# A change to a kernel

A Trainium2 kernel in Tile. Each change is traced through the code before it is run; then its result is given, and at the end why.

## The inputs

From the reference program:

~~~python
D_MODEL = 1024
BATCH = 1
SEQ = 1024
DEPTH = 2
HEAD_DIM = 128
EPS = 1e-6
ROPE_THETA = 500000.0
ROT_DIM = HEAD_DIM // 4
N_MEM = 256
MEM_HEADS = 4
DIL_GROUPS = ((128, 1), (512, 4), (2048, 16))
A_HEADS = 4
POOL_SIZES = (2, 4, 8, 16)
POOL_CH = 128
CHUNK = 128
C_GROUPS = 8
C_CH = 128
A_WIDTH = A_HEADS * HEAD_DIM
B_WIDTH = len(POOL_SIZES) * POOL_CH
C_WIDTH = C_GROUPS * C_CH
M_WIDTH = MEM_HEADS * HEAD_DIM
EVEN_MIX = A_WIDTH + B_WIDTH + M_WIDTH
ODD_MIX = C_WIDTH + M_WIDTH
A_QK_WIDTH = 2 * len(DIL_GROUPS) * A_WIDTH
EVEN_IN = A_QK_WIDTH + A_WIDTH + B_WIDTH + M_WIDTH + EVEN_MIX
ODD_IN = 2 * C_WIDTH + M_WIDTH + ODD_MIX
N_EVEN = (DEPTH + 1) // 2
N_ODD = DEPTH // 2
kernel_name = "hybrid_dilated_pool_gmlp_trunk"
_first_inputs = setup_inputs
_narrow_inputs = setup_inputs
~~~

The reference program's inputs, by name, type and shape:

~~~text
x: float32 [1, 1024, 1024]
mem: float32 [1, 256, 1024]
positions: int32 [1, 1024]
g_mem: float32 [1024]
even_norm_g: float32 [1, 1024]
even_w_in: float32 [1, 1024, 6144]
even_w_pool: float32 [1, 4, 128, 128]
even_pool_scale: float32 [1, 512]
even_w_mem_kv: float32 [1, 1024, 1024]
even_w_out: float32 [1, 1536, 1024]
odd_norm_g: float32 [1, 1024]
odd_w_in: float32 [1, 1024, 4096]
odd_ln_g: float32 [1, 1024]
odd_ln_b: float32 [1, 1024]
odd_w_s: float32 [1, 8, 128, 128]
odd_b_s: float32 [1, 8, 128]
odd_w_mem_kv: float32 [1, 1024, 1024]
odd_w_out: float32 [1, 1536, 1024]
final_norm_g: float32 [1024]
~~~

## The kernel

This version passes the check below. Parts that the changes do not touch are left out, as marked.

~~~python
from contextlib import ExitStack
from itertools import chain
import concourse.bass as bass
import concourse.tile as tile
from concourse import mybir
from concourse._compat import with_exitstack
F32 = mybir.dt.float32
F32R = mybir.dt.float32r
BF = mybir.dt.bfloat16
I32 = mybir.dt.int32
AF = mybir.ActivationFunctionType
OP = mybir.AluOpType
AX = mybir.AxisListType
EPS = 1e-6
SCALE = 128.0 ** -0.5
NEG = -1e36
PI = 3.141592653589793
MAGIC = 12582912.0
BIG = MAGIC * 1024.0
INV2PI_DIGITS = 159154943091895335768883763372514362034459645740456448747667344
KMIN = -3.0e38
W2 = 10
UB = 4
OY = 16
# ... lines 25 to 31 stand in the diff
    out, at = [], 14
    for _ in range(n):
        q = int(x * 2 ** at)
        out.append(float(Fraction(q, 2 ** at)))
        x -= Fraction(q, 2 ** at)
        at += 12
    return out
@with_exitstack
def trunk(ctx, tc, A):
    nc = tc.nc
    PS = bass.MemoryType.PSUM
    V, S, G, T, D = nc.vector, nc.scalar, nc.gpsimd, nc.tensor, nc.sync
    def pool(name, side="left"):
        st = ExitStack()
        return st, st.enter_context(tc.tile_pool(name=name, bufs=1, side=side, reuse_waits="tile"))
    fix = ctx.enter_context(tc.tile_pool(name="fix", bufs=1))
    psum = ctx.enter_context(tc.tile_pool(name="psum", bufs=1, space=PS))
    dram = ctx.enter_context(tc.tile_pool(name="dram", bufs=1, space=bass.MemoryType.DRAM))
    def bank(tag):
        return psum.tile([128, 512], F32, name=tag, tag=tag, bufs=dict(pj=4, s=2, tr=1, pv=1)[tag])
    def dt(name, shape):
        return dram.tile(shape, F32, name=name)
    mkv_d = dt("mkv_d", [2, 128, 2, 1024])
    v_d = dt("v_d", [1024, 512])
    qk_d = dt("qk_d", [6, 4, 128, 1024])
    num_d = dt("num_d", [4, 2, 128, 1024])
    st1_d = dt("st1_d", [2, 4, 1024])
    st2_d = dt("st2_d", [2, 4, 1024])
# ... lines 60 to 65 left out
    def at(t, off, ap):
        return bass.AP(tensor=t.tensor, offset=t.offset + off, ap=ap)
    ident = fix.tile([128, 128], F32, name="ident")
# ... lines 69 to 75 left out
    fix_r = ctx.enter_context(tc.tile_pool(name="fix_r", bufs=1, side="right", reuse_waits="tile"))
# ... lines 77 to 86 left out
    def split(raw, hi, lo, e=V):
        S.activation(hi, raw, AF.Copy)
        e.tensor_tensor(lo, raw, hi.bitcast(F32), op=OP.subtract)
    def w2(raw, e=V):
        hi = fix.tile([128, 4, 128], F32R, name="wh", tag="w2", bufs=W2)
        lo = fix.tile([128, 4, 128], F32R, name="wl", tag="w2", bufs=W2)
# ... lines 93 to 106 left out
    def prep_steps(i):
# ... lines 108 to 115 left out
        s3 = t()
        V.tensor_tensor(s3, a11, a21, op=OP.subtract)
        yield
        o[7] = w2(s3)
        s1 = t()
        V.tensor_tensor(s1, a21, a22, op=OP.add)
        s2 = t()
        V.tensor_tensor(s2, s1, a11, op=OP.subtract)
        yield
        o[6] = w2(s2)
        yield
        o[4] = w2(a22)
        yield
        o[5] = w2(s1)
        s4 = t()
        V.tensor_tensor(s4, a12, s2, op=OP.subtract)
        yield
        o[2] = w2(a12)
        yield
        o[3] = w2(s4)
    WC = [8]
# ... lines 137 to 142 left out
    sub, add = OP.subtract, OP.add
    def out_pieces(l, w, h):
        for j in range(6):
            for c in range(2):
                src = [at(w, h[q][j] * 131072 + c * 256, [[1024, 128], [512, 2], [1, 256]]) for q in range(2)]
                dst = at(wt_d, ((l * 6 + j) * 128) * 2048 + c * 256, [[2048, 128], [512, 4], [1, 256]])
                yield src, dst, ((3, 3, 1, sub), (1, 1, 0, sub), (0, 3, 0, add), (2, 2, 0, sub))
    def v_pieces(w):
        for c in range(2):
            for q in range(4):
                src = [at(w, h * 524288 + c * 131072 + q * 256, [[1024, 128], [262144, 2], [1, 256]]) for h in range(2)]
                dst = at(ws_d, c * 524288 + q * 256, [[4096, 128], [1024, 4], [1, 256]])
                yield src, dst, ((3, 2, 3, add), (2, 0, 2, sub), (0, 3, 0, sub), (1, 1, 0, sub))
    def sums_of(p, pieces):
        prev = None
        for src, dst, f in chain(pieces, ((None, None, None),)):
# ... lines 159 to 162 left out
                    D.dma_start(t[:, 2 * q:2 * q + 2, :], src[q])
            yield
            if prev:
                tt, dd, ff = prev
                for n, (o, x, y, op) in enumerate(ff):
                    V.tensor_tensor(tt[:, o, :], tt[:, x, :], tt[:, y, :], op=op)
                    if n == 1:
                        yield
                D.dma_start(dd, tt)
# ... lines 172 to 177 stand in the diff
        assert seq[i][0] is src and seq[i][1] == idx
        for _ in prep_steps(i):
            pass
        o = ops.pop(i)
        nxt = prep_steps(i + 1)
        def step():
# ... lines 184 to 189 stand in the diff
        u = lambda nm: up[0].tile([128, 512], F32, name=nm, tag="u", bufs=UB)
# ... lines 191 to 196 stand in the diff
        a, b, e = bank("pj"), bank("pj"), bank("pj")
        prod(a, 1, B11, True)
        m1 = u("m1")
        S.activation(m1, a, AF.Copy)
        step()
        prod(b, 7, TX[1], True)
        m7 = u("m7")
        S.activation(m7, b, AF.Copy)
        step()
        prod(a, 6, TX[0], False)
        u2 = u("u2")
        V.tensor_tensor(u2, a, m7, op=OP.add)
        step()
        prod(e, 4, TX[2], True)
        d, f = dst(1, 0)
        V.tensor_tensor(d, f(e), f(u2), op=OP.add)
        step()
        prod(a, 5, T1, False)
        d, f = dst(1, 1)
        V.tensor_tensor(d, f(a), f(m7), op=OP.add)
        step()
        raw_pair(i + 2)
        prod(b, 2, B21, True)
        d, f = dst(0, 0)
        V.tensor_tensor(d, f(b), f(m1), op=OP.add)
        step()
        prod(a, 3, B22, False)
        d, f = dst(0, 1)
# ... lines 225 to 230 stand in the diff
        def dst(blk, half):
            if permuted:
                d = xs[blk].rearrange("p (r q) -> p r q", r=4)[:, :, half * 128:half * 128 + 128]
                return d, lambda t: t.rearrange("p (q r) -> p r q", r=4)
            return xs[blk][:, half * 512:(half + 1) * 512], lambda t: t
        pair(src, idx, dst)
        return xs
    def open_T(p):
        tt = {j: (p.tile([128, 4, 512], F32R, name=f"t{j}h"), p.tile([128, 4, 512], F32R, name=f"t{j}l")) for j in (1, 0, 2)}
        txs[0] = [tt[j] for j in range(3)]
    def make_T(p):
        w = lambda nm: p.tile([128, 512], F32, name=nm, tag="tt", bufs=6)
        B = lambda kh, th: [x[kh][:, :, th * 512:th * 512 + 512].bitcast(F32) for x in (hTh, hTl)]
        b11, b12, b21, b22 = B(0, 0), B(0, 1), B(1, 0), B(1, 1)
        sub, add = OP.subtract, OP.add
        t1s = []
        place = lambda k: split(t1s[k], hTh[0][:, k, 512:], hTl[0][:, k, 512:])
        for k in range(4):
# ... lines 249 to 253 left out
            t1s.append(t1)
# ... lines 255 to 260 left out
            for j, x in ((1, w12), (0, w22), (2, w21)):
                split(x, txs[0][j][0][:, k, :], txs[0][j][1][:, k, :])
        return place
    def make_T2(p):
        w = lambda nm: p.tile([128, 512], F32, name=nm, tag="tt", bufs=3)
        B = lambda kh, th: [x[kh][:, :, th * 512:th * 512 + 512].bitcast(F32) for x in (hTh, hTl)]
        b11, b12, b21, b22 = B(0, 0), B(0, 1), B(1, 0), B(1, 1)
        sub, add = OP.subtract, OP.add
        t2s = [p.tile([128, 512], F32, name="t2", tag="tk", bufs=4) for k in range(4)]
        for k in range(4):
# ... lines 271 to 275 left out
            split(w11, hTh[0][:, k, 512:], hTl[0][:, k, 512:])
            V.tensor_tensor(t2, t2, w11, op=sub)
            split(t2, txs[0][0][0][:, k, :], txs[0][0][1][:, k, :])
        yield
        for k in range(4):
# ... lines 281 to 283 left out
            split(w11, txs[0][1][0][:, k, :], txs[0][1][1][:, k, :])
        yield
        for k in range(4):
# ... lines 287 to 289 left out
            split(w21, txs[0][2][0][:, k, :], txs[0][2][1][:, k, :])
    def rms_rstd(p, x, junk):
        ss = p.tile([128, 1], F32, name="ss", tag="ss", bufs=4)
        S.activation(junk, x, AF.Square, accum_out=ss)
        rs = p.tile([128, 1], F32, name="rs", tag="rs", bufs=4)
        V.tensor_scalar(ss, ss, 1.0 / 1024.0, EPS, op0=OP.mult, op1=OP.add)
        G.tensor_tensor(rs, ss, nhalf[:, 0:1], op=OP.pow)
        return rs
    def rms_part(p, x, junk):
        ss = p.tile([128, 1], F32, name="sp", tag="sp", bufs=4)
        S.activation(junk, x, AF.Square, accum_out=ss)
        V.tensor_scalar(ss, ss, 1.0 / 1024.0, EPS, op0=OP.mult, op1=OP.add)
        return ss
    def rms_join(p, x, junk, part):
        ss = p.tile([128, 1], F32, name="ss", tag="ss", bufs=4)
        S.activation(junk, x, AF.Square, accum_out=ss)
        rs = p.tile([128, 1], F32, name="rs", tag="rs", bufs=4)
        V.scalar_tensor_tensor(ss, ss, 1.0 / 1024.0, part, op0=OP.mult, op1=OP.add)
        G.tensor_tensor(rs, ss, nhalf[:, 0:1], op=OP.pow)
        return rs
    def norm_T(*a):
        for _ in norm_steps(*a):
            pass
    def norm_steps(p, x, gb, hT_hi, hT_lo, t, part=None, h=None):
# ... lines 314 to 316 left out
        V.scalar_tensor_tensor(h, x, rs, gb, op0=OP.mult, op1=OP.mult)
        yield
        for kk in range(2):
            pt = bank("s" if kk == 0 else ("tr", "pv")[t % 2])
            for k in range(4):
                T.transpose(pt[:, k * 128:(k + 1) * 128], h[:, (kk * 4 + k) * 128:(kk * 4 + k + 1) * 128], ident)
# ... lines 323 to 325 left out
            S.activation(oh, p3, AF.Copy)
            V.tensor_tensor(ol, p3, oh.bitcast(F32), op=OP.subtract)
    def chunk(p, src, e=V):
# ... lines 329 to 333 left out
        lo = p.tile([128, 1024], F32R, name="wcl", tag="wc", bufs=WC[0])
        split(raw, hi, lo, e)
        return [[x[:, c * 512:(c + 1) * 512] for c in range(2)] for x in (hi, lo)]
    def tok512(ps, hi_src, lo_src, chunks, t):
        ts = slice(t * 128, (t + 1) * 128)
        for k in range(8):
            wh, wl = chunks[k // 2]
            c = k % 2
            hi, lo = hi_src[k // 4][:, k % 4, ts], lo_src[k // 4][:, k % 4, ts]
            T.matmul(ps, hi, wh[c], start=(k == 0), stop=False)
            T.matmul(ps, hi, wl[c], start=False, stop=False)
# ... lines 345 to 391 stand in the diff
               [(1, 0, 2), (1, 1, 2), (2, 0, 2), (2, 1, 2)],
               [(0, 0, 2), (0, 1, 2), (0, 0, 3), (0, 1, 3)],
               [(1, 0, 3), (1, 1, 3), (2, 0, 3), (2, 1, 3)]]
    B23 = [0, 2, 3, 5]
    B1 = [(1, 0), (1, 2), (4, 0), (4, 2)]
    qkp = []
    for b in batches:
# ... lines 399 to 405 stand in the diff
    for n, i in A1B:
        plan(A["we"], (base[n] + i, base[n] + i + 1))
    for i in (0, 2):
        plan(A["wo"], (8 + i, 9 + i))
        plan(A["wo"], (20 + i, 21 + i))
    for g in range(0, 8, 2):
        plan(A["wo"], (g, g + 1))
        plan(A["wo"], (12 + g, 13 + g))
    WC[0] = 4
    s0, p0 = pool("p0")
    sx, xn = pool("xn", "right")
    sm, pm = pool("pm", "right")
# ... lines 418 to 421 left out
    for t in range(2):
        m = xn.tile([128, 1024], F32, name="xt", tag="xt", bufs=3)
        D.dma_start(m, A["mem"][t * 128:(t + 1) * 128, :])
        mem_t.append(m)
        if t == 0:
            D.dma_start(gb, bcast(A["g_mem"], 1024))
            D.dma_start(ident, A["ident"])
# ... lines 429 to 436 left out
    def m_w(raw):
        o = []
        for c in range(2):
            hi = p0.tile([128, 4, 128], F32R, name="mwh", tag="mw", bufs=MW)
            lo = p0.tile([128, 4, 128], F32R, name="mwl", tag="mw", bufs=MW)
            f = "p k c -> p (k c)"
            split(raw[:, c * 512:(c + 1) * 512], hi.rearrange(f), lo.rearrange(f))
            o.append((hi, lo))
# ... lines 445 to 448 left out
    def rope_angles():
        C = inv2pi_pieces(5)
        sw = [fix.tile([128, 512], F32, name="sw", tag="sw", bufs=3) for _ in range(3)]
# ... lines 452 to 464 left out
        V.tensor_tensor(a2, ang, a1f, op=OP.subtract)
        V.tensor_scalar(fr, a1f, C[4], None, op0=OP.mult)
# ... lines 467 to 482 left out
        S.activation(sn, fr, AF.Sin, scale=2 * PI)
        V.tensor_scalar(tt, fr, -1.0, None, op0=OP.mult)
        V.tensor_tensor(tt, tt, fr, op=OP.max)
        S.activation(cs, tt, AF.Sin, scale=-2 * PI, bias=halfpi)
    def mem_kv(l):
        for h in range(4):
            o = m_w(m_raw(A["kv1k" if l == 0 else "kv2k"][h]))
            ps = bank("pj")
            for k in range(8):
                hi, lo = o[k // 4]
# ... lines 493 to 532 left out
    for _ in prep_steps(0):
# ... lines 534 to 541 left out
    def rope_tables():
        sn, cs = sncs[:, 0, :], sncs[:, 1, :]
        for kind, src, dst, dstB in (("c", cs, Ct, CtB), ("s", sn, St, StB)):
            ex = pq.tile([128, 8, 4, 2, 16], F32, name="ex", tag="rope", bufs=3)
            s3 = src.rearrange("p (t f) -> p t f", t=8)
# ... lines 547 to 560 left out
        for dst, dstB in ((Ct, CtB), (St, StB)):
            V.tensor_copy(dstB.rearrange("p (r q) -> p r q", r=4), dst.rearrange("p (q r) -> p r q", r=4))
            yield
    def project_batch(bi, between=None):
        bo = batches[bi][0][0] != 0
        tiles = []
        for half in range(2):
            if half and between:
                side[0] = between()
            tiles += pair_tiles(pq, A["we"], qkp[bi * 2 + half], "X", 6, permuted=bo)
        g = pq.tile([128, 1024], F32, name="rg", tag="rope", bufs=3)
        for i, x in enumerate(tiles):
            D.dma_start(g[i * 32:(i + 1) * 32, :], x[96:128, :])
            D.dma_start(qk_d[bi, i, 0:96, :], x[0:96, :])
        return rotate(bi, g, CtB if bo else Ct, StB if bo else St)
    def rotate(bi, g, C, S_):
        w = pq.tile([128, 1024], F32, name="rw", tag="rope", bufs=3)
        yield
        yield
        V.stream_shuffle(w, g, [(i + 16) % 32 for i in range(32)])
        yield
        V.tensor_tensor(g, g, C, op=OP.mult)
        yield
        V.tensor_tensor(w, w, S_, op=OP.mult)
        yield
        V.tensor_tensor(g, g, w, op=OP.add)
        for i in range(4):
            D.dma_start(qk_d[bi, i, 96:128, :], g[i * 32:(i + 1) * 32, :])
    sums = sums_of(pq, chain(v_pieces(A["wov"]), out_pieces(0, A["woute"], H1)))
    for bi in range(6):
        side[1] = project_batch(bi, rope_tables if bi == 0 else None)
        if bi == 0:
            for _ in side[0]:
                pass
        side[0] = sums
    for x in side:
        for _ in x:
            pass
    sq.close()
    sb, pb = pool("pb")
    sat, pat = pool("pat", "right")
    msk = pat.tile([128, 768], BF, name="msk")
    D.dma_start(msk, A["mask23"])
    msk1 = pat.tile([128, 256], BF, name="msk1")
    D.dma_start(msk1, A["mask1"])
    icnt = pat.tile([128, 4, 16], F32, name="icnt")
    D.dma_start(icnt, A["icnt"])
    def softmax_tile(P, sl, mask, st, i):
        V.tensor_tensor_reduce(out=P, in0=sl, in1=mask, scale=1.0, scalar=KMIN, op0=OP.add, op1=OP.max,
                               accum_out=st[:, 0, i:i + 1])
        nm = pat.tile([128, 1], F32, name="nm", tag="nm", bufs=4)
        V.tensor_scalar(nm, st[:, 0, i:i + 1], -SCALE, None, op0=OP.mult)
        S.activation(P, P, AF.Exp, bias=nm, scale=SCALE, accum_out=st[:, 1, i:i + 1])
    def stats_out(st, d, h):
        tr = bank("tr")
        T.transpose(tr[:16, :128], st.rearrange("p a b -> p (a b)"), ident)
        row = pat.tile([16, 128], F32, name="row", tag="row", bufs=1)
        V.tensor_copy(row, tr[:16, :128])
# ... lines 619 to 708 stand in the diff
        t = p.tile([128, 1024], F32, name="gt", tag=tag, bufs=bufs)
        S.activation(t, z, AF.Tanh, scale=0.5)
        V.scalar_tensor_tensor(t, t, 1.0, z, op0=OP.add, op1=OP.mult)
        return t
    def y_out(p, l, r, o, z):
        t = gate(p, z, "t", 2)
        V.scalar_tensor_tensor(o, o, 0.5, t, op0=OP.mult, op1=OP.mult)
        D.dma_start(y_d[l][r], o)
# ... lines 717 to 725 stand in the diff
        c = pat.tile([16, 1024], F32, name="cw", tag="sl", bufs=2)
        r1 = c[:, :256].rearrange("p (a t) -> p a t", a=2)
        r2 = c[:, 256:512].rearrange("p (a r q) -> p a r q", a=2, r=4)
        w = c[:, 512:].rearrange("p (b r q) -> p b r q", b=4, r=4)
        D.dma_start(r1, at(st1_d, h0 * 1024, [[128, 16], [4096, 2], [1, 128]]))
        for a in range(2):
# ... lines 732 to 800 stand in the diff
        lo = p.tile([128, 512], F32R, name=tag + "l", tag=tag, bufs=n)
        split(src, hi, lo)
        return hi, lo
    def half_raw(src):
        raw = fix.tile([128, 1024], F32, name="raw", tag="raw", bufs=3)
        D.dma_start(raw[:, :512], src)
        return raw[:, :512]
    def out_first(p, w, h):
        return [to_ops(p, "ow", OW, half_raw(w[h[0][j], :, :512])) for j in range(6)]
    def out_proj(l, w, pw, first, h, x_src, g, sink, ahead=None):
# ... lines 811 to 813 left out
        y4 = [fix.tile([128, 4, 1024], F32, name="y4", tag="hT", bufs=4) for _ in range(3)]
# ... lines 815 to 817 left out
        sub, add = OP.subtract, OP.add
# ... lines 819 to 822 left out
        def prep(p, j):
            if p == 1:
                return yop(half_raw(yd[h[0][j], :, 512:])), first[j]
            if p == 7:
                D.dma_start(yt[j], yd[h[0][j]])
                s3 = fix.tile([128, 512], F32, name="sw", tag="sw", bufs=3)
                V.tensor_tensor(s3, q11[j], q21[j], op=sub)
                return yop(s3), wop(wsum(j, 3))
# ... lines 831 to 843 left out
        def mm(ps, i, op, start, stop):
            (yh, yl), (wh, wl) = op
            c = slice(i * 128, i * 128 + 128)
            T.matmul(ps, yh[:, c], wh, start=start, stop=False, skip_group_check=True)
            T.matmul(ps, yh[:, c], wl, start=False, stop=False, skip_group_check=True)
            T.matmul(ps, yl[:, c], wh, start=False, stop=stop, skip_group_check=True)
        a = [bank("pj") for _ in range(4)]
# ... lines 851 to 856 left out
        lo, hi = slice(0, 512), slice(512, 1024)
        order = (1, 7, 6, 2, 5, 4, 3)
        into = {1: ((0, lo),), 7: ((4, hi), (4, lo)), 6: ((4, lo),), 2: ((0, lo),), 5: ((4, hi),), 4: ((4, lo),)}
        ops = [prep(1, j) for j in range(6)]
        pf = gb = None
        for n, p in enumerate(order):
            b = a if p in (1, 6, 5, 3) else [bank(k) for k in ("s", "s", "tr", "pv")]
            nxt = []
            if p == 3:
                if ahead:
                    ahead()
                parts = [rms_part(pf, x[i][:, lo], m_tmp()) for i in range(4)]
                for i in range(4):
# ... lines 870 to 872 left out
                    late.append(sink(pf, gb, 4 + i, x[i], parts[i]))
                    next(late[-1], None)
                    for g_ in (late[i], late[4] if i == 2 else None):
                        for _ in g_ or ():
                            pass
                break
            for j in range(6):
                nxt.append(prep(order[n + 1], j))
# ... lines 881 to 893 left out
            if p == 4:
                late = [sink(pf, gb, i, x[4 + i], None) for i in range(4)]
                for g_ in late:
                    next(g_, None)
            ops = nxt
        sf.close()
        sxo.close()
        so.close()
# ... lines 902 to 908 stand in the diff
        D.dma_start(x1_d[t * 128:(t + 1) * 128, :], x)
        h = fix.tile([128, 1024], F32, name="raw", tag="raw", bufs=3) if t > 4 else None
        yield from norm_steps(p, x, gb, hTh, hTl, t, part, h)
    HB[0] = 5
    v_first = []
    def v_op(src):
        hi = fix.tile([128, 512], F32R, name="wvh", tag="w2", bufs=W2)
        lo = fix.tile([128, 512], F32R, name="wvl", tag="w2", bufs=W2)
        split(src, hi, lo)
        return hi, lo
    def v_ahead():
        for c in range(2):
            raw = load_raw(A["wov"][c])
            for q in range(2):
                v_first.append(v_op(raw[:, q * 512:(q + 1) * 512]))
    late_T = out_proj(0, A["woute"], pw, first, H1, A["x"], A["g_odd"], sink_mid, v_ahead)
    sw_.close()
    sln, pln = pool("pln", "right")
# ... lines 927 to 932 left out
    stt, ptt = pool("ptt2", "right")
    svv, pvv = pool("pvv", "right")
    def v_proj():
        rows = {}
        add = OP.add
        def wv(src):
            raw = pvv.tile([128, 1024], F32, name="vs", tag="vs", bufs=5)
# ... lines 940 to 950 left out
        a = [bank("pj") for _ in range(4)]
# ... lines 952 to 955 left out
        def out(i, tb, half, src, m=None):
            t = i + 4 * tb
            vt = pa.tile([128, 512], F32, name="vt", tag="u", bufs=UB)
            if m is None:
                S.activation(vt, src, AF.Copy)
            else:
                V.tensor_tensor(vt, src, m, op=add)
            V.bn_stats(lnst[:, t, half, :], vt)
            D.dma_start(v2_d[t * 128:(t + 1) * 128, half * 512:(half + 1) * 512], vt)
        order = (1, 2, 3, 5, 6, 7, 4)
        mk = make_T2(ptt)
        ops = v_first
        for n, p in enumerate(order):
            b = [bank(k) for k in ("s", "s", "tr", "pv")] if p in (3, 5) else a
            nxt = []
            for j in range(4):
# ... lines 972 to 974 left out
                for i in range(4):
                    c = slice(i * 128, i * 128 + 128)
                    xh, xl = rhs[p][j][0][:, c], rhs[p][j][1][:, c]
                    first = j == 0 and p in (1, 3, 5, 6)
# ... lines 979 to 996 left out
            if n == 0:
                for g_ in late_T:
                    for _ in g_:
                        pass
            if n in (1, 3, 4):
                next(mk, None)
# ... lines 1003 to 1005 left out
        for _ in prep_steps(cur[0]):
            pass
    v_proj()
    svv.close()
    stt.close()
    sb, pb = pool("pb2")
    sr, pr_ = pool("pr2", "right")
# ... lines 1013 to 1017 left out
    def spatial():
        lh2 = pb.tile([2, 8, 128], F32, name="lh2", tag="t", bufs=2)
        rh2 = pb.tile([2, 8, 128], F32, name="rh2", tag="t", bufs=2)
# ... lines 1021 to 1024 left out
        G.affine_select(out=wsT, in_=wsT, compare_op=OP.is_ge, fill=0.0, base=0, pattern=[[0, 8], [1, 128]],
                        channel_multiplier=-1)
        yield
# ... lines 1028 to 1031 left out
        V.scalar_tensor_tensor(lr[:, 1], mvv[:, :, 0], -1.0, lr[:, 0], op0=OP.mult, op1=OP.mult)
        yield
        for a in range(2):
            pr = bank("pv")
            T.matmul(pr[:1, :], ones, wsT[:, a * 4:a * 4 + 4, :].rearrange("p g t -> p (g t)"), start=True, stop=True)
            V.tensor_copy(rh2[0:1, a * 4:a * 4 + 4, :].rearrange("p g t -> p (g t)"), pr[:1, :])
            yield
        for a in range(2):
            pr = bank("pv")
            for g in range(4):
                T.matmul(pr[:, g * 128:(g + 1) * 128], lh2[:, a * 4 + g, :], rh2[:, a * 4 + g, :], start=True, stop=True)
            V.tensor_copy(Bg[:, a * 4:a * 4 + 4, :].rearrange("p g t -> p (g t)"), pr)
            yield
    st_, pmm = pool("pmm", "right")
# ... lines 1046 to 1053 stand in the diff
    def mixed(g, out):
        vgs = []
        for q in range(2):
            vg = pc_.tile([128, 8, 128], F32, name="vg", tag="vg", bufs=2)
            D.dma_start(vg, at(v2_d, (g + q) * 128, [[1024, 128], [128 * 1024, 8], [1, 128]]))
            vgs.append(vg)
        yield
        for q, vg in enumerate(vgs):
            for n in range(8):
                V.tensor_scalar(vg[:, n, :], vg[:, n, :], lr[:, 0, n:n + 1], lr[:, 1, n:n + 1], op0=OP.mult, op1=OP.add)
            mx = pc_.tile([128, 8, 128], F32, name="mx", tag="mx", bufs=2)
            out.append(mx.rearrange("p n t -> p (n t)"))
            yield
            for a in range(2):
                pm_ = bank(("s", "s", "tr", "pv")[q * 2 + a])
                for n in range(4):
                    T.matmul(pm_[:, n * 128:(n + 1) * 128], vg[:, a * 4 + n, :], wsT[:, g + q, :], start=True, stop=True)
                V.scalar_tensor_tensor(mx[:, a * 4:a * 4 + 4, :], pm_.rearrange("p (n t) -> p n t", n=4),
                                       smalls[:, 4 + g + q:5 + g + q], Bg[:, g + q:g + q + 1, :].to_broadcast([128, 4, 128]),
                                       op0=OP.mult, op1=OP.add)
                yield
    spre, ppre = pool("ppre", "right")
    side[0] = sums_of(ppre, out_pieces(1, A["wouto"], H2))
    mx = []
    side[1] = mixed(0, mx)
    next(side[1])
    for g in range(0, 8, 2):
        us = pair_tiles(pb, A["wo"], (g, g + 1), "X", 4)
        for _ in side[1]:
            pass
        for q in range(2):
            V.tensor_tensor(us[q], us[q], mx[q], op=OP.mult)
        if g < 6:
            mx = []
            side[1] = mixed(g + 2, mx)
            next(side[1])
        if g == 6:
            for _ in side[0]:
                pass
            spre.close()
            sc.close()
            sr.close()
            sln.close()
            sw_, pw = pool("ow1", "right")
            first = out_first(pw, A["wouto"], H2)
        for q, z in enumerate(pair_tiles(pb, A["wo"], (12 + g, 13 + g), "X", 4)):
            y_out(pb, 1, g + q, us[q], z)
    sb.close()
    sa.close()
    def sink_out(p, gb, t, x, part):
        h = p.tile([128, 1024], F32, name="h", tag="h", bufs=2)
        rs = rms_rstd(p, x, h) if part is None else rms_join(p, x[:, 512:], h[:, 512:], part)
        for c in ((slice(0, 1024),) if part is None else (slice(0, 512), slice(512, 1024))):
            V.scalar_tensor_tensor(x[:, c], x[:, c], rs, gb[:, c], op0=OP.mult, op1=OP.mult)
# ... lines 1108 to 1111 left out
def _layout(inp):
# ... lines 1113 to 1156 left out
    for hf in range(2):
        off = qq + 128 * hf - np.arange(128 * hf + 128)[None, :]
# ... lines 1159 to 1174 left out
~~~

## The check

Each version is built for the chip and then run in the instruction-level simulator with its race detector on. The run must end, and the outputs must be finite and agree with the reference within bounds. A version can fail by a data race, a semaphore race, a deadlock, NaN or inf, wrong values, a read of memory that it has not written, or a refusal by the build. The simulator fills memory that was never written with NaN and refuses most reads of bytes that still belong to an earlier tile. Tile gives a tile its slot at its first write; tiles of one tag take their slots in the order in which the code first writes them, while other ready work may be reordered; a deadlock over slots is found when the kernel is built.

## Change 1, to the kernel above

~~~diff
--- before.py
+++ after.py
@@ -25,7 +25,7 @@
 OW = 14
 MR = 6
 MW = 16
-TASKS = "A0 X0 P0 B0 Z0 X2 A1 B1 W0 P2 B2 A2 A3 C0 Z2 Y0 Q0 B3 W2 S0 M0 N0 Q2 M2 C2 N2 Y2".split()
+PAIRS = "X0 Z0 X2 Z2 Y0 Q0 N0 Q2 N2 Y2".split()
 def inv2pi_pieces(n):
     from fractions import Fraction
     x = Fraction(INV2PI_DIGITS, 10 ** 63)
@@ -172,6 +172,27 @@
                 yield
             prev = (t, dst, f)
     side = [iter(()), iter(())]
+    units, flying, dense, done = [], [], [False], [0]
+    def turn():
+        for g in list(flying):
+            try:
+                next(g)
+            except StopIteration:
+                flying.remove(g)
+                done[0] += 1
+        if units:
+            g = units.pop(0)()
+            next(g)
+            flying.append(g)
+    def land():
+        while units or flying:
+            turn()
+    def reach(n):
+        while done[0] < n:
+            turn()
+    def drain(n):
+        for _ in side[n]:
+            pass
     def pair(src, idx, dst):
         i = cur[0]
         cur[0] += 1
@@ -184,6 +205,7 @@
             next(nxt, None)
             for x in side:
                 next(x, None)
+            turn()
         quad = lambda kk, c: [(hTh[kk][:, k, c:c + 512], hTl[kk][:, k, c:c + 512]) for k in range(4)]
         B11, T1, B21, B22 = quad(0, 0), quad(0, 512), quad(1, 0), quad(1, 512)
         TX = [[(x[:, k, :], y[:, k, :]) for k in range(4)] for x, y in txs[0]]
@@ -191,6 +213,8 @@
         def prod(ps, p, B, start):
             hi, lo = o[p]
             for k in range(4):
+                if k == 2 and dense[0]:
+                    turn()
                 for w, m in ((hi, B[k][0]), (hi, B[k][1]), (lo, B[k][0])):
                     T.matmul(ps, w[:, k, :], m, start=(start and k == 0 and w is hi and m is B[k][0]),
                              stop=(k == 3 and w is lo), skip_group_check=True)
@@ -225,6 +249,7 @@
         S.activation(d, f(a), AF.Copy)
         for _ in nxt:
             pass
+        step()
     up = [None]
     def pair_tiles(p, src, idx, tag, bufs, permuted=False):
         xs = [p.tile([128, 1024], F32, name="X", tag=tag, bufs=bufs) for _ in range(2)]
@@ -345,47 +370,59 @@
             T.matmul(ps, lo, wh[c], start=False, stop=(k == 7))
     def bcast(ap, n, off=0):
         return bass.AP(tensor=ap.tensor, offset=ap.offset + off, ap=[[0, 128], [1, n]])
-    def mem_attention(p, l, h, qm, dst):
-        kv = p.tile([128, 512], F32, name="kv", tag="vs", bufs=2)
-        mk, mv = kv[:, :256], kv[:, 256:].rearrange("p (b c) -> p b c", b=2)
-        D.dma_start(mk, mkv_d[l, :, 0, h * 256:(h + 1) * 256])
-        D.dma_start(mv, at(mkv_d, l * 262144 + 1024 + h * 128, [[2048, 128], [512, 2], [1, 128]]))
+    def mem_units(p, l, h, qm):
+        d = {}
         def two(tag, n, src):
             x = [p.tile([128, 512], F32R, name=tag + c, tag=tag, bufs=n) for c in "hl"]
             split(src, x[0], x[1])
             return x
-        kvp = two("kvs", 4, kv)
-        for half in range(2):
-            qs = two("qs", 2, qm[:, half * 512:(half + 1) * 512])
-            pv = bank("pv")
-            for pr in range(2):
-                sp = bank("s")
-                s3 = sp.rearrange("p (a k) -> p a k", a=2)
-                t0 = pr * 2
-                for a in range(2):
-                    for n, (i, j) in enumerate(((1, 0), (0, 0), (0, 1))):
-                        T.matmul(s3[:, a, :], qs[i][:, (t0 + a) * 128:(t0 + a + 1) * 128], kvp[j][:, :256],
-                                 start=n == 0, stop=n == 2)
-                st = p.tile([128, 6], F32, name="mst", tag="mst", bufs=4)
-                V.reduce_max(st[:, 0:2], s3, axis=AX.X)
-                V.tensor_scalar(st[:, 0:2], st[:, 0:2], -SCALE, None, op0=OP.mult)
-                P = p.tile([128, 2, 256], F32, name="P", tag="P", bufs=3)
-                for a in range(2):
-                    S.activation(P[:, a, :], s3[:, a, :], AF.Exp, bias=st[:, a:a + 1], scale=SCALE,
-                                 accum_out=st[:, 2 + a:3 + a])
-                V.reciprocal(st[:, 4:6], st[:, 2:4])
-                tr = bank("tr")
-                t3 = tr.rearrange("p (k a c) -> p k a c", k=2, a=2)
-                for a in range(2):
-                    V.tensor_scalar(P[:, a, :], P[:, a, :], st[:, 4 + a:5 + a], None, op0=OP.mult)
-                    for kb in range(2):
-                        T.transpose(t3[:, kb, a, :], P[:, a, kb * 128:(kb + 1) * 128], ident)
-                PT = two("PTs", 4, tr)
+        def unit(half, pr):
+            cols = slice(half * 512, (half + 1) * 512)
+            if half + pr == 0:
+                kv = p.tile([128, 512], F32, name="kv", tag="vs", bufs=2)
+                D.dma_start(kv[:, :256], mkv_d[l, :, 0, h * 256:(h + 1) * 256])
+                D.dma_start(kv[:, 256:].rearrange("p (b c) -> p b c", b=2),
+                            at(mkv_d, l * 262144 + 1024 + h * 128, [[2048, 128], [512, 2], [1, 128]]))
+            yield
+            if half + pr == 0:
+                d["kv"] = two("kvs", 4, kv)
+            if pr == 0:
+                d["q"] = two("qs", 2, qm[:, cols])
+            kvp, qs = d["kv"], d["q"]
+            sp = bank("s")
+            s3 = sp.rearrange("p (a k) -> p a k", a=2)
+            for a in range(2):
+                for n, (i, j) in enumerate(((1, 0), (0, 0), (0, 1))):
+                    T.matmul(s3[:, a, :], qs[i][:, (pr * 2 + a) * 128:(pr * 2 + a + 1) * 128], kvp[j][:, :256],
+                             start=n == 0, stop=n == 2)
+            st = p.tile([128, 6], F32, name="mst", tag="mst", bufs=4)
+            V.reduce_max(st[:, 0:2], s3, axis=AX.X)
+            V.tensor_scalar(st[:, 0:2], st[:, 0:2], -SCALE, None, op0=OP.mult)
+            P = p.tile([128, 2, 256], F32, name="P", tag="P", bufs=3)
+            for a in range(2):
+                S.activation(P[:, a, :], s3[:, a, :], AF.Exp, bias=st[:, a:a + 1], scale=SCALE,
+                             accum_out=st[:, 2 + a:3 + a])
+            V.reciprocal(st[:, 4:6], st[:, 2:4])
+            for a in range(2):
+                V.tensor_scalar(P[:, a, :], P[:, a, :], st[:, 4 + a:5 + a], None, op0=OP.mult)
+            yield
+            tr = bank("tr")
+            t3 = tr.rearrange("p (k a c) -> p k a c", k=2, a=2)
+            for a in range(2):
                 for kb in range(2):
-                    for n, (i, j) in enumerate(((0, 1), (0, 0), (1, 0))):
-                        T.matmul(pv[:, pr * 256:(pr + 1) * 256], kvp[i][:, 256 + kb * 128:384 + kb * 128],
-                                 PT[j][:, kb * 256:(kb + 1) * 256], start=(kb == 0 and n == 0), stop=(kb == 1 and n == 2))
-            S.activation(dst[:, half * 512:(half + 1) * 512], pv, AF.Copy)
+                    T.transpose(t3[:, kb, a, :], P[:, a, kb * 128:(kb + 1) * 128], ident)
+            PT = two("PTs", 4, tr)
+            yield
+            if pr == 0:
+                d["pv"] = bank("pv")
+            pv = d["pv"]
+            for kb in range(2):
+                for n, (i, j) in enumerate(((0, 1), (0, 0), (1, 0))):
+                    T.matmul(pv[:, pr * 256:(pr + 1) * 256], kvp[i][:, 256 + kb * 128:384 + kb * 128],
+                             PT[j][:, kb * 256:(kb + 1) * 256], start=(kb == 0 and n == 0), stop=(kb == 1 and n == 2))
+            if pr == 1:
+                S.activation(qm[:, cols], pv, AF.Copy)
+        return [lambda half=half, pr=pr: unit(half, pr) for half in range(2) for pr in range(2)]
     batches = [[(1, 0, 0), (1, 1, 0), (2, 0, 0), (2, 1, 0)],
                [(0, 0, 0), (0, 1, 0), (0, 0, 1), (0, 1, 1)],
                [(1, 0, 1), (1, 1, 1), (2, 0, 1), (2, 1, 1)],
@@ -399,7 +436,7 @@
         bl = [(g * 2 + s) * 4 + h for g, s, h in b]
         qkp += [(bl[0], bl[1]), (bl[2], bl[3])]
     XB, QM, ZA, ZB, ZM = 24, 28, 32, 36, 40
-    A1B = [(dict(X="xb", Z="zb", Y="za", Q="qm", N="zm")[t[0]], int(t[1:])) for t in TASKS if t[0] in "XZYQN"]
+    A1B = [(dict(X="xb", Z="zb", Y="za", Q="qm", N="zm")[t[0]], int(t[1:])) for t in PAIRS]
     base = dict(xb=XB, qm=QM, za=ZA, zb=ZB, zm=ZM)
     for q in qkp:
         plan(A["we"], q)
@@ -619,90 +656,114 @@
         for a in range(2):
             D.dma_start(at(d, a * 4096 + h * 1024, [[128, 8], [1, 128]]), row[a * 8:(a + 1) * 8, :])
     def att23(h):
-        st = pat.tile([128, 2, 8], F32, name="st", tag="st", bufs=2)
-        for rp in range(2):
-            pv = bank("pv")
-            for r2 in range(2):
-                r = rp * 2 + r2
-                sl = pat.tile([128, 4, 256], F32, name="sl", tag="sl", bufs=2)
-                D.dma_start(sl, at(qk_d, B23[h] * 524288 + r * 256, [[1024, 128], [131072, 4], [1, 256]]))
-                vb = pat.tile([128, 2, 128], F32, name="vb", tag="vs", bufs=2)
-                D.dma_start(vb, at(v_d, r * 512 + h * 128, [[2048, 128], [262144, 2], [1, 128]]))
-                tr = bank("tr")
-                for hf in range(2):
-                    sp = bank("s")
-                    hs = slice(hf * 128, hf * 128 + 128)
-                    w = hf * 128 + 128
-                    for g in range(2):
-                        T.matmul(sp[:, g * w:g * w + w], sl[:, 2 * g, hs], sl[:, 2 * g + 1, :w], start=True, stop=True)
-                    P = pat.tile([128, 512], F32, name="P", tag="P", bufs=3)[:, :2 * w]
-                    softmax_tile(P, sp[:, :2 * w], msk[:, hf * 256:hf * 256 + 2 * w], st, r * 2 + hf)
-                    V.tensor_tensor(P[:, :w], P[:, :w], P[:, w:], op=OP.add)
-                    for kb in range(hf + 1):
-                        T.transpose(tr[:, (hf + kb) * 128:(hf + kb) * 128 + 128], P[:, kb * 128:(kb + 1) * 128], ident)
-                PT = pat.tile([128, 384], F32, name="PT", tag="PT", bufs=2)
-                (V.tensor_copy if r2 else S.copy)(PT, tr[:, :384])
-                o = pv[:, r2 * 256:(r2 + 1) * 256]
-                T.matmul(o, vb[:, 0, :], PT[:, :256], start=True, stop=False, skip_group_check=True)
-                T.matmul(o[:, 128:], vb[:, 1, :], PT[:, 256:], start=False, stop=True, skip_group_check=True)
-            n = pat.tile([128, 512], F32, name="n", tag="n2", bufs=2)
-            S.activation(n, pv, AF.Copy)
-            D.dma_start(num_d[h, 1, :, rp * 512:(rp + 1) * 512], n)
-        stats_out(st, st2_d, h)
+        d = {}
+        def unit(r):
+            r2 = r % 2
+            sl = pat.tile([128, 4, 256], F32, name="sl", tag="sl", bufs=2)
+            D.dma_start(sl, at(qk_d, B23[h] * 524288 + r * 256, [[1024, 128], [131072, 4], [1, 256]]))
+            yield
+            if r == 0:
+                d["st"] = pat.tile([128, 2, 8], F32, name="st", tag="st", bufs=2)
+            vb = pat.tile([128, 2, 128], F32, name="vb", tag="vs", bufs=2)
+            D.dma_start(vb, at(v_d, r * 512 + h * 128, [[2048, 128], [262144, 2], [1, 128]]))
+            Ps = []
+            for hf in range(2):
+                sp = bank("s")
+                hs = slice(hf * 128, hf * 128 + 128)
+                w = hf * 128 + 128
+                for g in range(2):
+                    T.matmul(sp[:, g * w:g * w + w], sl[:, 2 * g, hs], sl[:, 2 * g + 1, :w], start=True, stop=True)
+                P = pat.tile([128, 512], F32, name="P", tag="P", bufs=3)[:, :2 * w]
+                softmax_tile(P, sp[:, :2 * w], msk[:, hf * 256:hf * 256 + 2 * w], d["st"], r * 2 + hf)
+                V.tensor_tensor(P[:, :w], P[:, :w], P[:, w:], op=OP.add)
+                Ps.append(P)
+            yield
+            tr = bank("tr")
+            for hf in range(2):
+                for kb in range(hf + 1):
+                    T.transpose(tr[:, (hf + kb) * 128:(hf + kb) * 128 + 128], Ps[hf][:, kb * 128:(kb + 1) * 128], ident)
+            PT = pat.tile([128, 384], F32, name="PT", tag="PT", bufs=2)
+            (V.tensor_copy if r2 else S.copy)(PT, tr[:, :384])
+            yield
+            if r2 == 0:
+                d["pv"] = bank("pv")
+            o = d["pv"][:, r2 * 256:(r2 + 1) * 256]
+            T.matmul(o, vb[:, 0, :], PT[:, :256], start=True, stop=False, skip_group_check=True)
+            T.matmul(o[:, 128:], vb[:, 1, :], PT[:, 256:], start=False, stop=True, skip_group_check=True)
+            if r2 == 1:
+                n = pat.tile([128, 512], F32, name="n", tag="n2", bufs=2)
+                S.activation(n, d["pv"], AF.Copy)
+                D.dma_start(num_d[h, 1, :, (r - 1) * 256:(r + 1) * 256], n)
+            if r == 3:
+                stats_out(d["st"], st2_d, h)
+        return [lambda r=r: unit(r) for r in range(4)]
     def att1(h):
-        st = pat.tile([128, 2, 8], F32, name="st", tag="st", bufs=2)
         b, i0 = B1[h]
-        for tp in range(2):
-            pv = bank("pv")
-            for u in range(2):
-                t0 = tp * 4 + u * 2
-                first = t0 == 0
-                sl = pat.tile([128, 2, 384], F32, name="sl", tag="sl", bufs=2)
-                vs = pat.tile([128, 3, 128], F32, name="vs", tag="vs", bufs=2)
-                c = 128 if first else 0
-                off = (t0 - 1) * 128 + c
-                D.dma_start(sl[:, :, c:], at(qk_d, (b * 4 + i0) * 131072 + off, [[1024, 128], [131072, 2], [1, 384 - c]]))
-                D.dma_start(vs[:, c // 128:, :], at(v_d, off * 512 + h * 128, [[512, 128], [65536, 3 - c // 128], [1, 128]]))
-                tr = bank("tr")
-                sp = bank("s")
-                t4 = tr.rearrange("p (a k c) -> p a k c", k=2, a=2)
-                for a in range(2):
-                    lo = 128 if t0 + a == 0 else 0
-                    s = sp[:, a * 256 + lo:a * 256 + 256]
-                    T.matmul(s, sl[:, 0, 128 + a * 128:256 + a * 128], sl[:, 1, a * 128 + lo:a * 128 + 256], start=True, stop=True)
-                    P = pat.tile([128, 256], F32, name="P", tag="P", bufs=3)
-                    softmax_tile(P[:, lo:], s, msk1[:, lo:], st, t0 + a)
-                    for kb in range(lo // 128, 2):
-                        T.transpose(t4[:, a, kb, :], P[:, kb * 128:(kb + 1) * 128], ident)
-                lo = 128 if first else 0
-                PT = pat.tile([128, 512], F32, name="PT", tag="PT", bufs=2)
-                (V.tensor_copy if u else S.copy)(PT[:, lo:], tr[:, lo:])
-                p4 = PT.rearrange("p (a k c) -> p a k c", a=2, k=2)
-                for a in range(2):
-                    o = pv[:, (u * 2 + a) * 128:(u * 2 + a + 1) * 128]
-                    kbs = [kb for kb in range(2) if t0 + a - 1 + kb >= 0]
-                    for kb in kbs:
-                        T.matmul(o, vs[:, a + kb, :], p4[:, a, kb, :], start=(kb == kbs[0]), stop=(kb == 1))
-            n = pat.tile([128, 512], F32, name="n", tag="n2", bufs=2)
-            S.activation(n, pv, AF.Copy)
-            D.dma_start(num_d[h, 0, :, tp * 512:(tp + 1) * 512], n)
-        stats_out(st, st1_d, h)
+        d = {}
+        def unit(tp, u):
+            t0 = tp * 4 + u * 2
+            first = t0 == 0
+            c = 128 if first else 0
+            off = (t0 - 1) * 128 + c
+            sl = pat.tile([128, 2, 384], F32, name="sl", tag="sl", bufs=2)
+            D.dma_start(sl[:, :, c:], at(qk_d, (b * 4 + i0) * 131072 + off, [[1024, 128], [131072, 2], [1, 384 - c]]))
+            yield
+            if first:
+                d["st"] = pat.tile([128, 2, 8], F32, name="st", tag="st", bufs=2)
+            vs = pat.tile([128, 3, 128], F32, name="vs", tag="vs", bufs=2)
+            D.dma_start(vs[:, c // 128:, :], at(v_d, off * 512 + h * 128, [[512, 128], [65536, 3 - c // 128], [1, 128]]))
+            sp = bank("s")
+            Ps = []
+            for a in range(2):
+                lo = 128 if t0 + a == 0 else 0
+                s = sp[:, a * 256 + lo:a * 256 + 256]
+                T.matmul(s, sl[:, 0, 128 + a * 128:256 + a * 128], sl[:, 1, a * 128 + lo:a * 128 + 256], start=True, stop=True)
+                P = pat.tile([128, 256], F32, name="P", tag="P", bufs=3)
+                softmax_tile(P[:, lo:], s, msk1[:, lo:], d["st"], t0 + a)
+                Ps.append(P)
+            yield
+            tr = bank("tr")
+            t4 = tr.rearrange("p (a k c) -> p a k c", k=2, a=2)
+            for a in range(2):
+                for kb in range(1 if t0 + a == 0 else 0, 2):
+                    T.transpose(t4[:, a, kb, :], Ps[a][:, kb * 128:(kb + 1) * 128], ident)
+            PT = pat.tile([128, 512], F32, name="PT", tag="PT", bufs=2)
+            (V.tensor_copy if u else S.copy)(PT[:, c:], tr[:, c:])
+            yield
+            if u == 0:
+                d["pv"] = bank("pv")
+            p4 = PT.rearrange("p (a k c) -> p a k c", a=2, k=2)
+            for a in range(2):
+                o = d["pv"][:, (u * 2 + a) * 128:(u * 2 + a + 1) * 128]
+                kbs = [kb for kb in range(2) if t0 + a - 1 + kb >= 0]
+                for kb in kbs:
+                    T.matmul(o, vs[:, a + kb, :], p4[:, a, kb, :], start=(kb == kbs[0]), stop=(kb == 1))
+            if u == 1:
+                n = pat.tile([128, 512], F32, name="n", tag="n2", bufs=2)
+                S.activation(n, d["pv"], AF.Copy)
+                D.dma_start(num_d[h, 0, :, tp * 512:(tp + 1) * 512], n)
+            if t0 == 6:
+                stats_out(d["st"], st1_d, h)
+        return [lambda tp=tp, u=u: unit(tp, u) for tp in range(2) for u in range(2)]
     def pool_branch(g, xb, dst):
         w = 2 << g
+        wp = pat.tile([128, 128], F32, name="wp", tag="wp", bufs=1)
+        D.dma_start(wp, A["w_pool"][:, g, :])
         cur_, sh = xb, 1
         for i in range(g + 1):
             nxt = pb.tile([128, 1024], F32, name="ps", tag="t", bufs=2)
             V.tensor_tensor(nxt[:, sh:], cur_[:, sh:], cur_[:, :1024 - sh], op=OP.add)
             S.activation(nxt[:, :sh], cur_[:, :sh], AF.Copy)
             cur_, sh = nxt, sh * 2
+            if i % 2:
+                yield
         e = pat.tile([128, 16], F32, name="pe", tag="pe", bufs=2)
         V.tensor_tensor(e, cur_[:, 0:16], icnt[:, g, :], op=OP.mult)
         V.scalar_tensor_tensor(cur_[:, 16:], cur_[:, 16:], 1.0 / w, xb[:, 16:], op0=OP.mult, op1=OP.subtract)
         V.tensor_tensor(cur_[:, 0:16], e, xb[:, 0:16], op=OP.subtract)
-        wp = pat.tile([128, 128], F32, name="wp", tag="vs", bufs=2)
-        D.dma_start(wp, A["w_pool"][:, g, :])
+        yield
         for half in range(2):
-            pv = bank(("pv", "tr")[half])
+            pv = bank("s")
             T.matmul(pv, wp, cur_[:, half * 512:half * 512 + 512], start=True, stop=True)
             S.activation(dst[:, half * 512:(half + 1) * 512], pv, AF.Copy, scale=smalls[:, g:g + 1])
     def gate(p, z, tag, bufs):
@@ -717,9 +778,6 @@
     def e_pair(n, i):
         idx = base[n] + i
         return pair_tiles(pb, A["we"], (idx, idx + 1), "X", 4)
-    def z_pair(n, i, o):
-        for q, z in enumerate(e_pair(n, i)):
-            y_out(pb, 0, base[n] - ZA + i + q, o[q], z)
     def t_tile():
         return pb.tile([128, 1024], F32, name="ct", tag="t", bufs=2)
     def weights(h0):
@@ -732,69 +790,83 @@
             for h in range(2):
                 D.dma_start(r2[h * 8:(h + 1) * 8, a], at(st2_d, a * 4096 + (h0 + h) * 1024, [[32, 8], [256, 4], [1, 32]]))
         rq = lambda x: x.rearrange("p (q r) -> p r q", r=4)
+        yield
+        yield
         V.tensor_tensor(w[:, 0], rq(r1[:, 0]), r2[:, 0], op=OP.max)
         V.tensor_tensor(w[:, 1], rq(r1[:, 0]), w[:, 0], op=OP.subtract)
         V.tensor_tensor(w[:, 2], r2[:, 0], w[:, 0], op=OP.subtract)
         S.activation(w[:, 1:3], w[:, 1:3], AF.Exp, scale=SCALE)
+        yield
         V.tensor_tensor(w[:, 0], w[:, 1], rq(r1[:, 1]), op=OP.mult)
         V.tensor_tensor(w[:, 3], w[:, 2], r2[:, 1], op=OP.mult)
         V.tensor_tensor(w[:, 0], w[:, 0], w[:, 3], op=OP.add)
+        yield
         V.reciprocal(w[:, 0], w[:, 0])
         for a in range(2):
             V.tensor_tensor(rq(r1[:, a]), w[:, 1 + a], w[:, 0], op=OP.mult)
         D.dma_start(at(rr_d, h0 * 1024, [[128, 16], [4096, 2], [1, 128]]), r1)
-    def mix(h0):
-        o = [pb.tile([128, 1024], F32, name="O", tag="O", bufs=2) for _ in range(2)]
+        yield
+    def mix(h0, o):
+        o += [pb.tile([128, 1024], F32, name="O", tag="O", bufs=2) for _ in range(2)]
         nat = lambda x: x.rearrange("p (q r) -> p q r", r=4)
         for q in range(2):
             h = h0 + q
             t = t_tile()
             D.dma_start(o[q], num_d[h, 0])
             D.dma_start(t, bcast(rr_d, 1024, h * 1024))
+            yield
             V.tensor_tensor(o[q], o[q], t, op=OP.mult)
             n, t = t_tile(), t_tile()
             D.dma_start(n, num_d[h, 1])
             D.dma_start(t, bcast(rr_d, 1024, 4096 + h * 1024))
+            yield
             V.tensor_tensor(nat(t), nat(t), n.rearrange("p (r q) -> p q r", r=4), op=OP.mult)
+            yield
             V.tensor_tensor(o[q], o[q], t, op=OP.add)
-        return o
     def pools(i, xb):
         for q in range(2):
-            pool_branch(i + q, xb[q], xb[q])
-    def mems(p, l, i, qm):
-        for q in range(2):
-            mem_attention(p, l, i + q, qm[q], qm[q])
-    kept = {}
-    def run(task):
-        nonlocal sat, pat
-        k, i = task[0], int(task[1:])
-        if k == "A":
-            att1(i)
-        if k == "B":
-            att23(i)
-        if k == "X":
-            kept["x", i] = e_pair("xb", i)
-        if k == "P":
-            pools(i, kept["x", i])
-        if k == "Z":
-            z_pair("zb", i, kept["x", i])
-        if k == "W":
-            weights(i)
-        if k == "C":
-            kept["o", i] = mix(i)
-        if k == "Y":
-            z_pair("za", i, kept["o", i])
-        if k == "S":
-            sat.close()
-            sat, pat = pool("pat1", "right")
-        if k == "Q":
-            kept["q", i] = e_pair("qm", i)
-        if k == "M":
-            mems(pat, 0, i, kept["q", i])
-        if k == "N":
-            z_pair("zm", i, kept["q", i])
-    for task in TASKS[:-1]:
-        run(task)
+            yield from pool_branch(i + q, xb[q], xb[q])
+    def z_pair(n, i, o):
+        zs = e_pair(n, i)
+        land()
+        drain(0)
+        drain(1)
+        for q, z in enumerate(zs):
+            y_out(pb, 0, base[n] - ZA + i + q, o[q], z)
+    for h in range(4):
+        units += att1(h) + att23(h)
+    o0, o2 = [], []
+    xb = e_pair("xb", 0)
+    side[0] = pools(0, xb)
+    zs = e_pair("zb", 0)
+    drain(0)
+    for q, z in enumerate(zs):
+        y_out(pb, 0, base["zb"] - ZA + q, xb[q], z)
+    xb = e_pair("xb", 2)
+    side[0] = pools(2, xb)
+    reach(16)
+    side[1] = chain(weights(0), mix(0, o0))
+    zs = e_pair("zb", 2)
+    drain(0)
+    for q, z in enumerate(zs):
+        y_out(pb, 0, base["zb"] - ZA + 2 + q, xb[q], z)
+    z_pair("za", 0, o0)
+    side[1] = weights(2)
+    qm = e_pair("qm", 0)
+    drain(1)
+    sat.close()
+    sat, pat = pool("pat1", "right")
+    dense[0] = True
+    for i in (0, 2):
+        units += mem_units(pat, 0, i, qm[0]) + mem_units(pat, 0, i + 1, qm[1])
+        z_pair("zm", i, qm)
+        if i == 0:
+            dense[0] = False
+            side[1] = mix(2, o2)
+            qm = e_pair("qm", 2)
+            drain(1)
+            dense[0] = True
+    dense[0] = False
     sat.close()
     def to_ops(p, tag, n, src):
         hi = p.tile([128, 512], F32R, name=tag + "h", tag=tag, bufs=n)
@@ -902,7 +974,7 @@
         return late[5:]
     sw_, pw = pool("ow0", "right")
     first = out_first(pw, A["woute"], H1)
-    run(TASKS[-1])
+    z_pair("za", 2, o2)
     sb.close()
     sa.close()
     def sink_mid(p, gb, t, x, part):
@@ -1046,8 +1118,13 @@
     side[0] = spatial()
     for i in (0, 2):
         qm = pair_tiles(pb, A["wo"], (8 + i, 9 + i), "X", 4)
-        mems(pmm, 1, i, qm)
-        for q, z in enumerate(pair_tiles(pb, A["wo"], (20 + i, 21 + i), "X", 4)):
+        drain(0)
+        units += mem_units(pmm, 1, i, qm[0]) + mem_units(pmm, 1, i + 1, qm[1])
+        dense[0] = True
+        zs = pair_tiles(pb, A["wo"], (20 + i, 21 + i), "X", 4)
+        land()
+        dense[0] = False
+        for q, z in enumerate(zs):
             y_out(pb, 1, 8 + i + q, qm[q], z)
     st_.close()
     sc, pc_ = pool("pc", "right")
~~~

### Trace

1. The diff, in order.
 - `TASKS` becomes `PAIRS`, ten projection names.
 - New `units`, `flying`, `dense`, `done` with `turn`, `land`, `reach`, `drain`.
 - `step()` also calls `turn()`; `prod` calls it at `k == 2` when dense; `pair` gains a final `step()`.
 - `mem_attention` becomes `mem_units`: tags vs, kvs, qs, mst, P, PTs; banks s, tr, pv.
 - `A1B` reads `PAIRS`.
 - `att23` and `att1` become four-stage generators: tags sl, st, vs, P, PT, n2; banks s, tr, pv.
 - `pool_branch` yields, gets tag wp (bufs 1), and uses bank s.
 - `weights`, `mix`, `pools` become generators; the task runner becomes straight code; the last `za` call and the odd-layer memory loop change.

2. The plan order. `PAIRS` gives xb0, zb0, xb2, zb2, za0, qm0, zm0, qm2, zm2, za2. The code calls `e_pair("xb", 0)`, zb 0, xb 2, zb 2, `z_pair("za", 0, o0)`, qm 0, zm 0, qm 2, zm 2, and last `z_pair("za", 2, o2)`. The ten agree, so `assert seq[i][0] is src and seq[i][1] == idx` holds.

3. The pipeline shape. A unit has three yields, so four `next` calls. One turn advances the oldest first: unit k stage 3, k+1 stage 2, k+2 stage 1, then k+3 starts stage 0. All units have equal length, so they finish in FIFO order, and `done` counts them so.

4. Slots in attention.
 - sl (2): stage 1 of k+2 reads its tile before k+3 writes a new one.
 - vs (2): written in stage 1, read in stage 3; at k+2's write, k has already finished in that turn and only k+1 is live.
 - P (3): stage 2 of k+1 transposes both its tiles before stage 1 of k+2 writes two.
 - PT (2): read by k, then written by k+1.
 - st (2): att1's st and att23's st overlap one turn or so; the third comes four turns after the second, when the first has passed `stats_out`.
 All fit.

5. Banks. pv (1) is taken at `r2 == 0` stage 3 and finished one turn later by `S.activation(n, d["pv"], AF.Copy)`; does anything take pv between? `pool_branch` now takes "s", `stats_out` takes tr, and the pair uses pj. No. tr (1): in the turn where k runs `stats_out`, that tile is copied to `row` before k+1 calls `bank("tr")`. s (2): each is consumed by the softmax or pool copy in its own step. The second att23 half's `start=True` clears bits over the bank but not data (the Trainium skill, PSUM), and the first half's group is complete by then. Its second matmul adds on columns the first has just set.

6. First-unit bounds. att1, t0 = 0: c = 128, off = 0; sl columns 128 to 383 are written. a = 0 uses lo = 128, P[:, 128:], and the transpose starts at kb 1, so t4 covers columns 128 to 511. `PT[:, c:]` copies precisely those, and `kbs` is [1] for a = 0. Middle, t0 = 4: off = 384, full width. Last, t0 = 6: a = 1 fills st column 7, then `stats_out`. att23: r = 1 stores columns 0:512, r = 3 stores 512:1024; tr columns 0, 128, 256 are all written before `tr[:, :384]` is read. No unwritten byte is read.

7. DRAM order. `weights(0)` reads st1_d and st2_d of heads 0 and 1, and `mix(0)` num_d of the same. Units go in as att1(0), att23(0), att1(1), att23(1): 16 units, and `reach(16)` emits all of them first. `weights(2)` follows `land()` in `z_pair("za", 0, o0)`, after all 32. `mix(2, o2)` starts after `weights(2)` was drained, so rr_d is written.

8. cw shares tag sl with the units during zb2. Can that lock? cw holds one slot for about five steps. The remaining units need one slot at a time, since each sl is read in stage 1 before the next write. Even if a later sl had to await cw itself, the ops that release cw need only st DRAM rows already written, so no cycle forms.

9. Tag t (2) in pb during zb2 is shared by pools, mix and `gate`. The pair has seven steps (after products 1, 7, 6, 4, 5, 2 and the end). pools(2): 2 yields for g = 2 and 3 for g = 3, so it ends at step 6. weights(0) has 5 yields; at step 6 it ends and mix loads its first t; at step 7 mix multiplies and allocates n and t. Both slots are then held when the `y_out` calls want gate tiles. Deadlock? The release of n is the multiply into `nat(t)`, emitted in za0's first step; its inputs are two DMAs from num_d and rr_d. The next add needs that and o[0]. Neither depends on a gate tile nor on za0's X tiles, so both are ready work that may be scheduled past the waiting Tanh. The gate then gets its slots, the xb and zb tiles release, and za0's X tiles follow. mix's q = 1 tile comes after the gates in tag order, and the gates need nothing from it. Tight, but acyclic.

10. Other side lifetimes. za0's steps 1 to 5 finish mix(0); `drain(1)` precedes `y_out` on o0. O (2): o2 is allocated after o0's use. wp (1): each branch's last matmul precedes the next branch's load, since `yield from` runs them in sequence. `drain(1)` after qm 0 finishes cw before `sat.close()`, and all units have landed. `pat` is rebound in `trunk` itself, so later generators see it.

11. Memory units. kv is loaded in stage 0, split in stage 1. kvs (4) serves two heads; the third head's split comes eight turns after the first's, when its last pv has run. qs (2) is read by pr 0 and pr 1 in stage 1 before the next half's split. Writing `qm[:, cols]` in stage 3 of pr 1 follows that half's split and touches only those columns. Eight units and three draining turns fit 14 dense turns; `land()` covers any rest before `y_out`. A turn inside `prod` writes s, tr, pv while pj accumulates, so no first-matmul flag reaches the open pj bank.

12. Odd layer. `spatial` uses pv and both slots of tag t; `drain(0)` ends it before memory units begin and before `y_out`. `land()` precedes `st_.close()`, and `mixed` finds lr and Bg complete.

13. The extra `step()`. `nxt` is exhausted there, and `next(nxt, None)` returns. rotate, rope_tables, sums_of and mixed only advance earlier in the same order. `rotate` has its 5 yields within 14 steps per batch.

14. Space and names. The visible growth is wp, 128 × 4 = 512 bytes per partition; the pool totals stand in left-out lines and cannot be formed. GpSimd gets no new PSUM operand.

15. Weighing. No step met a fault. The riskiest access is the gate tile of zb2 while mix holds both t slots; it closes on `V.tensor_tensor(nat(t), nat(t), n.rearrange("p (r q) -> p q r", r=4), op=OP.mult)`, whose inputs are only DMAs. The forecast is a pass, with a residual risk of a slot deadlock or lack of space at the build.

Verdict before the run: it passes the check (chance of passing: 80 in 100).

### Result

The version passed the check. It also gave the right result on a Trainium2 chip.

## Why change 1 passed

A near version produced NaN or inf:

~~~text
NonfiniteError: st2_d_68 has 1024 nan elements, 100%
~~~

From that version to this one:

~~~diff
--- before.py
+++ after.py
@@ -173,5 +173,5 @@
             prev = (t, dst, f)
     side = [iter(()), iter(())]
-    units, flying, dense = [], [], [False]
+    units, flying, dense, done = [], [], [False], [0]
     def turn():
         for g in list(flying):
@@ -180,4 +180,5 @@
             except StopIteration:
                 flying.remove(g)
+                done[0] += 1
         if units:
             g = units.pop(0)()
@@ -186,4 +187,7 @@
     def land():
         while units or flying:
+            turn()
+    def reach(n):
+        while done[0] < n:
             turn()
     def drain(n):
@@ -246,4 +250,5 @@
         for _ in nxt:
             pass
+        step()
     up = [None]
     def pair_tiles(p, src, idx, tag, bufs, permuted=False):
@@ -840,4 +845,5 @@
     xb = e_pair("xb", 2)
     side[0] = pools(2, xb)
+    reach(16)
     side[1] = chain(weights(0), mix(0, o0))
     zs = e_pair("zb", 2)
~~~

The place that could most easily have broken is `weights(0)`, which reads `st1_d` and `st2_d` of heads 0 and 1 through DRAM. The rule comes from the code: a read emitted before its writer finds bytes never written, and the simulator fills those with NaN.

A unit takes four turns, so n turns finish n − 3 units. `att23(1)` ends with unit 16, which runs `stats_out(d["st"], st2_d, h)` in turn 19. `pair` without the last `step()` makes 6 turns, so the near version has made 18 turns, with 15 units finished, after its three pairs. In the next step `for x in side` precedes `turn()`, so `weights(0)` emits its load one turn too early. Head 0 is written by then, and so is `st1_d` of head 1. Only head 1 of `st2_d` is missing. The load `[[32, 8], [256, 4], [1, 32]]` has 8 × 4 × 32 = 1024 elements, which matches "1024 nan elements, 100%"; likely the `a = 0`, `h = 1` load.

In this version the added `step()` makes 7 turns a pair: 21 turns, 18 units finished, before `weights(0)`. `reach(16)` then finds `done[0]` at 18 and makes no turn; it states the condition explicitly. Either edit alone should suffice by this count (not run).

The trace in hindsight. Step 7 decided it: it asked who writes `st2_d` before `weights(0)` reads it. Its one false statement is "`reach(16)` emits all of them first". By then 3 × 7 = 21 turns have finished 18 units, so its loop makes no turn; the extra `step()` has emitted them. Step 13 checked that `step()` only for harm and missed this. Step 11's "eight turns after the first's" is also wrong: the third head's units are queued only after the first two heads' units have landed and the next qm pair has made its 7 turns, so by count its split comes 21 turns after the first's; the conclusion about kvs stands. Step 15 named the gate tiles as the riskiest access, while the near version broke at step 7's place. The result settles step 9's slot question, which rested on the scheduler reordering ready work, and step 14's space total, which rested on left-out lines.

To carry over. When blocks are cut into generators advanced by a step counter, count the turns made before each consumer of a DRAM buffer is first advanced, and compare with the turn that emits the buffer's last write. Note which of the two is advanced first within a step.
